# A change to a kernel

A Trainium2 kernel in raw Bass. Each change is traced through the code before it is run; then its result is given, and at the end why.

## The inputs

From the reference program:

~~~python
D_MODEL = 1024
BATCH = 1
SEQ = 1024
DEPTH = 1
HEAD_DIM = 64
GDN_HEADS = 6
GDN_DIM = GDN_HEADS * HEAD_DIM
GDN_CONV = 4
GDN_CHUNK = 64
NSA_HEADS = 6
NSA_KV_HEADS = 2
NSA_GROUP = NSA_HEADS // NSA_KV_HEADS
NSA_DIM = NSA_HEADS * HEAD_DIM
NSA_KV_DIM = NSA_KV_HEADS * HEAD_DIM
CMP_STRIDE = 16
CMP_LEN = 2 * CMP_STRIDE
SEL_BLOCK = 64
SEL_TOPK = 8
WINDOW = 512
Q_BLOCK = 128
CONV_CH = 256
CONV_WIDTH = 31
MIX_DIM = GDN_DIM + NSA_DIM + CONV_CH
D_FF = 2816
FFN_CONV = 3
ROPE_THETA = 10000.0
EPS = 1e-6
NEG = -1e30
FORCE = 1e4
SPLIT_SIZES = (GDN_DIM, GDN_DIM, GDN_DIM, GDN_DIM, GDN_HEADS, GDN_HEADS,
               NSA_DIM, NSA_KV_DIM, NSA_KV_DIM, NSA_KV_DIM, NSA_KV_DIM, NSA_KV_DIM, NSA_KV_DIM,
               3 * NSA_HEADS, 2 * CONV_CH)
IN_DIM = sum(SPLIT_SIZES)
kernel_name = "hybrid_gdn_nsa_conformer_block"
_drawn_inputs = setup_inputs
def setup_inputs(seed: int = 0) -> dict:
    key = jax.random.key(seed)
    ks = jax.random.split(key, 26)
    f32 = jnp.float32
    nrm = lambda k, shape, sc: jax.random.normal(k, shape, f32) * sc
    gain = lambda k, n: 1.0 + 0.05 * jax.random.normal(k, (DEPTH, n), f32)
    dt = jnp.exp(jax.random.uniform(ks[10], (DEPTH, GDN_HEADS), f32, math.log(1e-3), math.log(1e-1)))
    return {
        "x": jax.random.normal(ks[0], (BATCH, SEQ, D_MODEL), f32),
        "positions": (jnp.arange(SEQ, dtype=jnp.int32)[None, :]
                      + jax.random.randint(ks[1], (BATCH, 1), 0, SEQ, dtype=jnp.int32)),
        "norm_mix_pre": gain(ks[2], D_MODEL),
        "norm_mix_post": gain(ks[3], D_MODEL),
        "norm_ffn_pre": gain(ks[4], D_MODEL),
        "norm_ffn_post": gain(ks[5], D_MODEL),
        "w_in": nrm(ks[6], (DEPTH, D_MODEL, IN_DIM), D_MODEL ** -0.5),
        "w_out": nrm(ks[7], (DEPTH, MIX_DIM, D_MODEL), MIX_DIM ** -0.5),
        "gdn_conv_w": nrm(ks[8], (DEPTH, GDN_CONV, 3 * GDN_DIM), GDN_CONV ** -0.5),
        "gdn_a_log": jnp.log(jax.random.uniform(ks[9], (DEPTH, GDN_HEADS), f32, 1.0, 16.0)),
        "gdn_dt_bias": dt + jnp.log(-jnp.expm1(-dt)),
        "gdn_norm_g": gain(ks[11], HEAD_DIM),
        "nsa_cmp_wk": nrm(ks[12], (DEPTH, CMP_LEN, HEAD_DIM, HEAD_DIM), (CMP_LEN * HEAD_DIM) ** -0.5),
        "nsa_cmp_wv": nrm(ks[13], (DEPTH, CMP_LEN, HEAD_DIM, HEAD_DIM), (CMP_LEN * HEAD_DIM) ** -0.5),
        "nsa_cmp_pe_k": nrm(ks[14], (DEPTH, CMP_LEN, HEAD_DIM), 0.02),
        "nsa_cmp_pe_v": nrm(ks[15], (DEPTH, CMP_LEN, HEAD_DIM), 0.02),
        "cc_dw_w": nrm(ks[16], (DEPTH, CONV_WIDTH, CONV_CH), CONV_WIDTH ** -0.5),
        "cc_dw_b": nrm(ks[17], (DEPTH, CONV_CH), 0.02),
        "cc_ln_g": gain(ks[18], CONV_CH),
        "cc_ln_b": nrm(ks[19], (DEPTH, CONV_CH), 0.02),
        "ffn_w_up": nrm(ks[20], (DEPTH, D_MODEL, 2 * D_FF), D_MODEL ** -0.5),
        "ffn_conv_w": nrm(ks[21], (DEPTH, FFN_CONV, 2 * D_FF), FFN_CONV ** -0.5),
        "ffn_w_down": nrm(ks[22], (DEPTH, D_FF, D_MODEL), D_FF ** -0.5),
    }
def setup_inputs(seed=0):
    import zlib
    import numpy as np
    out = dict(_drawn_inputs(seed))
    spreads = {}
    factors = {'nsa_cmp_pe_k': 22.322, 'nsa_cmp_pe_v': 4.584, 'cc_dw_b': 3.027, 'cc_ln_b': 5.28}
    for name, (base, spread) in spreads.items():
        noise = np.random.default_rng([zlib.crc32(name.encode()), seed]).standard_normal(out[name].shape)
        drawn = base * np.exp(spread * noise) if base else spread * noise
        out[name] = __import__('jax').numpy.asarray(drawn.astype(out[name].dtype))
    for name, factor in factors.items():
        out[name] = (out[name] * factor).astype(out[name].dtype)
    return out
~~~

## The kernel

This version passes the check below. Parts that the changes do not touch are left out, as marked.

~~~python
import math
from contextlib import ExitStack
import numpy as np
import concourse.bass as bass
from concourse import mybir
F32 = mybir.dt.float32
BF16 = mybir.dt.bfloat16
I32 = mybir.dt.int32
ACT = mybir.ActivationFunctionType
ALU = mybir.AluOpType
AX = mybir.AxisListType
P = 128
S = 1024
D = 1024
NT = S // P
KD = D // P
HD = 64
GH = 6
GDIM = GH * HD
CH = 64
NH = 6
KV = 2
GRP = NH // KV
# ... lines 24 to 26 left out
SLC = 64
NSLC = S // SLC
TOPK = 8
# ... lines 30 to 38 left out
_W = (GDIM, GDIM, GDIM, GDIM, GH, GH, NH * HD, 128, 128, 128, 128, 128, 128, 3 * NH, 2 * CCH)
# ... lines 40 to 42 left out
TM_BLOCKS = [(C_GZ, GDIM + 2 * GH), (C_NKS, 512), (C_NQ, NH * HD + 3 * NH)]
CM_TILES = [(b, j) for b, (_, n) in enumerate(CM_BLOCKS) for j in range(n // P)]
class Regions:
    def __init__(self, arena):
        self.arena = arena
    def view(self, at, shape, dtype=F32):
# ... lines 49 to 52 left out
        if len(shape) > 1:
            names = " ".join(f"d{i}" for i in range(len(shape)))
            v = v.rearrange(f"p ({names}) -> p {names}", **{f"d{i}": n for i, n in enumerate(shape)})
        return v
def bc(ap, dim, n):
    v = ap.unsqueeze(dim)
    shape = list(v.shape)
    shape[dim] = n
    return v.broadcast_to(shape)
class Count:
    def __init__(self, sem):
        self.sem, self.n = sem, 0
    def up(self, ins):
        ins.then_inc(self.sem, 1)
        self.n += 1
        return ins
    def settle(self, eng):
        eng.wait_ge(self.sem, self.n)
def inv_freq():
    return (1.0 / (np.float32(THETA) ** (np.arange(0, HD, 2, dtype=np.float32) / np.float32(HD)))).astype(np.float32)
PC_GMIX, PC_GFFN, PC_GCONV, PC_CCW, PC_CCB, PC_LNG, PC_LNB, PC_GNG = 0, 8, 16, 52, 114, 116, 118, 120
PC_FCONV, PC_PEK, PC_PEV = 128, 128 + 3 * 2 * NF, 128 + 3 * 2 * NF + CLEN
CM_ORDER = [(0, 0), (0, 2), (0, 1), (0, 3)] + CM_TILES[4:]
CM_AFTER = [1 + max(i for i, (b, _) in enumerate(CM_ORDER) if b == n) for n in range(len(CM_BLOCKS))]
BLOCKS = CM_BLOCKS + TM_BLOCKS
NCM = len(CM_BLOCKS)
def merge(*lists):
    tagged = [((i + 0.5) / len(l), n, s) for n, l in enumerate(lists) for i, s in enumerate(l)]
    return [s for _, _, s in sorted(tagged, key=lambda x: x[:2])]
LEVELS = 6
def gdn_prepare(t):
    steps = [("A1a", t), ("A1r", t), ("A1s", t), ("A1n", t), ("A1b", t), ("A2a", t), ("A2b", t), ("A3a", t), ("A3b", t)]
    for l in range(LEVELS):
        steps.append(("M", t, l))
        if 1 <= l < LEVELS - 1:
            steps.append(("X", t, l))
        steps.append(("XT", t, l))
    return steps + [("A4", t)]
def gdn_scan(t):
    return [("B1", t, 0), ("B2", t, 0), ("B1", t, 1), ("B2", t, 1), ("B3", t), ("C1", t), ("C1r", t), ("C1s", t), ("C1n", t), ("C2", t)]
def win_blocks(t):
    return max(0, t - WINDOW // P), t + 1
def key_blocks(t, kind):
    return (0, t + 1) if kind == 0 else win_blocks(t)
def batches(t, kind):
    k0, k1 = key_blocks(t, kind)
    n = -(-(k1 - k0) // 4)
    cut = [k0 + (k1 - k0) * i // n for i in range(n + 1)]
# ... lines 101 to 125 stand in the diff
        return b1 - b0
    if step[0] == "Ns":
        k0, k1 = key_blocks(step[1], step[2])
        return k1 - k0 + 1
    return 3 if step[0] in ("Nq", "Nc1", "Nc2", "Nc3", "No") else 1 if step[0] == "Nidx" else 0
def fill_gaps(steps, fillers):
    total = sum(map(cost, steps))
    out, done, used = [], 0.0, 0
    for s in steps:
        if s == GAP:
            n = int(len(fillers) * done / total)
            out += fillers[used:n]
            used = n
        else:
            out.append(s)
            done += cost(s)
    return out + fillers[used:]
# ... lines 143 to 149 stand in the diff
    "wo_mm": ("cm_done", 15),
    "v_tp": ("h_tp", 8),
    "up_mm": ("tm_done", 24),
    "dn_mm": ("kT_done", 8),
    "dn_t": ("cc_tp", 8),
    "wo_hi": ("w_hi", 32),
    "w_sq": ("ssq", 8),
    "w_ln": ("rms", 8),
    "w_rs": ("tap0", 9),
    "v_sq": ("qkv_ready", 9),
    "v_ln": ("z_out", 8),
    "v_rs": ("kT_out", 8),
    "v_hi": ("h_hi", 8),
    "up_hi": ("w_hi", 40),
    "up_tap": ("tm_act", 24),
    "up_silu": ("cu_out", 4),
    "a_hi": ("rope_tab", 2),
    "f_sq": ("ssq", 16),
    "f_ln": ("rms", 16),
    "f_rs": ("tap0", 17),
    "dn_hi": ("w_hi", 62),
    "w_y": ("h_scaled", 8),
    "v_hn": ("h_gained", 8),
    "v_hg": ("conv_done", 9),
    "wcol": ("cat_out", 4),
    "up_c1": ("rot_mul", 16),
    "up_conv": ("cc_tok", 8),
    "y_out": ("cc_st", 8),
    "f_y": ("cc_ag", 8),
    "wo_lo": ("w_lo", 32),
    "x1": ("h_lo", 8),
    "v_lo": ("rot", 32),
    "up_lo": ("w_lo", 40),
    "up_prod": ("ident_ready", 2),
    "a_lo": ("rot", 40),
    "dn_lo": ("w_lo", 62),
    "fin": ("h_lo", 16),
    "wo_st0": ("w_st0", 128),
    "wo_st1": ("w_st1", 128),
    "wo_st2": ("w_st2", 128),
    "wo_st3": ("w_st3", 128),
    "xr_in0": ("x_in0", 32),
    "xr_in1": ("x_in1", 32),
    "up_st0": ("x_in2", 32),
# ... lines 194 to 199 left out
def build(nc, a, out, scratch):
    ctx = ExitStack()
    with ctx:
        sem_names = {}
        def sem(name):
            if name not in sem_names:
                sem_names[name] = ctx.enter_context(nc.semaphore(name))
            return sem_names[name]
# ... lines 208 to 212 left out
        psum = ctx.enter_context(nc.psum_tensor("psum", [P, 8, 512], F32))
# ... lines 214 to 222 left out
        zab = R.view(29696, [NT, GDIM + 2 * GH])
        qr = R.view(32864, [NT, GRP, KV, HD])
        vsw = R.view(35936, [NT, 2, KV * HD])
# ... lines 226 to 257 left out
        gate = small([NT, 3 * NH])
# ... lines 259 to 284 left out
        cmx, csum = small([NH]), small([NH])
        nmx, psums, coef = small([2]), small([2 * NH]), small([NH])
        pg = small([CH + 1])
        imp, rank = small([NSLC]), small([NSLC])
        selb = small([KV, NSLC])
        selT = small([KV, P], BF16)
# ... lines 291 to 338 left out
        vcbd = mix1([3, P])
# ... lines 340 to 344 left out
        qpad = mix2([KV, GRP, P])
        Pb = [mix2([S]) for _ in range(2)]
        PTs = [mix2([512]) for _ in range(2)]
        oacc = mix2([NH, HD])
        otmp = mix2([NH, HD])
        mtmp_n = otmp.rearrange("p h d -> p (h d)").rearrange("p (h c) -> p h c", h=3)
        csc = mix2([NH, CH])
# ... lines 352 to 383 left out
        tp_ps = [psum[:, 6 + s, :] for s in range(2)]
        block = ctx.enter_context(nc.Block())
        x_d, w_in = a["x"], a["w_in"]
        def conf_transpose(pe, t):
            if t == 0:
                pe.wait_ge(sem("cc_conv"), 1)
                pe.wait_ge(sem("kT_out"), NT)
            if t >= 2:
                pe.wait_ge(sem("cc_tok"), t - 1)
            for c in range(2):
                ins = pe.transpose(tp_ps[t % 2][:, c * P:(c + 1) * P], cacc[:, c, t * P:(t + 1) * P], ident)
            ins.then_inc(sem("cc_tp"), 1)
        def conf_stats(v, t):
            v.wait_ge(sem("cc_tp"), t + 1)
            v.tensor_copy(ctok[:, t], tp_ps[t % 2][:, 0:CCH]).then_inc(sem("cc_tok"), 1)
            v.wait_ge(sem("cc_tok"), t + 1)
            v.bn_stats(lnst[:, t], ctok[:, t]).then_inc(sem("cc_st"), 1)
            v.wait_ge(sem("cc_st"), t + 1)
            v.bn_aggr(lnag[:, t], lnst[:, t]).then_inc(sem("cc_ag"), 1)
        def conf_dve(v):
            v.wait_ge(sem("cc_rt"), 1)
            v.reciprocal(lnr, rstd).then_inc(sem("cc_rs"), 1)
            v.wait_ge(sem("cc_rs"), 1)
            for t in range(NT):
                v.tensor_scalar(ctok[:, t], ctok[:, t], lnag[:, t, 0:1], lnr[:, t:t + 1], ALU.subtract, ALU.mult)\
                    .then_inc(sem("cc_nrm"), 1)
        def conf_back(pe):
            for t in range(NT):
                pe.wait_ge(sem("cc_nrm"), t + 1)
                if t == 0:
                    pe.wait_ge(sem("cat_out"), 4)
                for c in range(2):
                    ins = pe.transpose(cm_ps[c][:, t * P:(t + 1) * P], ctok[:, t, c * P:(c + 1) * P], ident)
            ins.then_inc(sem("cc_bk"), 1)
        def conf_act(act):
            act.wait_ge(sem("cc_ag"), NT)
            act.activation(rstd, lnag[:, :, 1], ACT.Sqrt, bias=eps_c).then_inc(sem("cc_rt"), 1)
            act.wait_ge(sem("cc_bk"), 1)
            for c in range(2):
                act.activation(cact[:, c], cm_ps[c], ACT.Silu, scale=pcol[:, PC_LNG + c:PC_LNG + c + 1],
                               bias=pcol[:, PC_LNB + c:PC_LNB + c + 1]).then_inc(sem("cc_act"), 1)
            act.wait_ge(sem("cc_act"), 2)
            act.wait_ge(sem("tm_done"), 3 * NT)
            act.activation(mix_hi[:, 6:8, :], cact, ACT.Copy).then_inc(sem("cc_hi"), 1)
# ... lines 428 to 433 stand in the diff
            c = slice(rows.start, rows.stop)
            return dst[rows, :, c], src[rows]
        LO, HI = slice(0, CH), slice(CH, P)
        def mixer_loads(sp):
            sp.dma_start(dtb, a["gdn_dt_bias"][0].partition_broadcast(P)).then_inc(sem("gp_in"), 16)
            sp.dma_start(alog, a["gdn_a_log"][0].partition_broadcast(P)).then_inc(sem("gp_in"), 16)
            sp.wait_ge(sem("wc_zero"), 1)
            for w, dst, name in (("nsa_cmp_wk", wck, "wck_in"), ("nsa_cmp_wv", wcv, "wcv_in")):
                if dst is wcv:
                    sp.wait_ge(sem("wc_zero"), 2)
                for kv in range(KV):
                    r = slice(HD * kv, HD * kv + HD)
                    sp.dma_start(dst[r, :, HD * kv:HD * kv + HD], a[w][0].rearrange("l d e -> d l e")).then_inc(sem(name), 16)
            sp.wait_ge(sem("vc_out"), 4)
            for p, kv in ((0, 0), (1, 1), (2, 1)):
                sp.dma_start(vcbd[CH:CH + NCMP, p, HD:P], qn.rearrange("p h d -> p (h d)")[0:NCMP, P + HD * kv:P + HD * kv + HD])\
                    .then_inc(sem("vcbd_in"), 16)
        def mixer_pool(pool):
            own = Count(sem("pool_own2"))
            def fill(m, value):
                own.up(pool.memset(m, value))
            def keep(m, pattern, base, cm, fill_, op=ALU.is_ge):
                own.settle(pool)
                own.up(pool.affine_select(out=m, in_=m, compare_op=op, fill=fill_, base=base, pattern=pattern, channel_multiplier=cm))
            pool.wait_ge(sem("w_hi"), 4 * len(BLOCKS))
            pool.wait_ge(sem("w_lo"), 4 * len(BLOCKS))
            fill(ones_c, 1.0)
            fill(tri, 1.0)
            keep(tri, [[1, NSLC], [-1, NSLC]], 0, 0, 0.0, ALU.is_gt)
            for m in (maskD, negI, Ic, Ucum, SL):
                fill(m, 0.0)
            for m in (Umask, strict):
                fill(m, 1.0)
            for m in (causal, far):
                fill(m, 0.0)
            fill(cmask, 0.0)
            fill(blk_of[0:NSLC], 1.0)
            fill(nm, -1.0)
            fill(half_ones[0], 0.0)
            fill(half_ones[1], 0.0)
            fill(forced, 0.0)
            fill(scored, 1.0)
            own.settle(pool)
            for rows in (LO, HI):
# ... lines 478 to 499 left out
            keep(blk_of[0:NSLC], [[1, S]], 0, -SLC, 0.0)
            keep(blk_of[0:NSLC], [[-1, S]], SLC - 1, SLC, 0.0)
            for i in range(4):
                for half, rows in enumerate((LO, HI)):
# ... lines 504 to 519 left out
            pool.memset(vcbd, 0.0).then_inc(sem("kc_zero"), 1)
# ... lines 521 to 556 left out
            def C1(t):
                pool.wait_ge(sem("c_on"), t + 1)
                pool.tensor_tensor(on, on, zab[:, t, 0:GDIM].rearrange("p (h d) -> p h d", h=GH), ALU.mult).then_inc(sem("c_og"), 1)
# ... lines 560 to 563 left out
            def Nc1(t):
                if t == 0:
                    pool.wait_ge(sem("n_pcn"), 1)
                    pool.affine_select(out=csc, in_=csc, compare_op=ALU.is_ge, fill=0.0, base=-(CLEN - 1),
                                       pattern=[[0, NH], [-STRIDE, CH]], channel_multiplier=1).then_inc(sem("n_pc0"), 1)
# ... lines 569 to 571 left out
            def Nc3(t):
                add(t, 0)
            def Ne(t, kind):
                if kind == 0:
                    add(t, 1)
            def No(t):
# ... lines 578 to 580 left out
            run(dict(A1b=A1b, A3a=A3a, A3b=A3b, C1n=C1, C2=C2, Nc1b=Nc1, Nc3=Nc3, Ne=Ne, No=No))
        def run(steps):
            for step in MIX:
                if step[0] in steps:
                    steps[step[0]](*step[1:])
        def mixer_act(act):
# ... lines 587 to 594 left out
            act.activation(stat_c, zab[:, :, GDIM + GH:], ACT.Exp, scale=-1.0).then_inc(sem("gp_e"), 1)
# ... lines 596 to 599 left out
            for c in range(2):
                for par, rows in enumerate((LO, HI)):
# ... lines 602 to 606 left out
            for p, kv in ((0, 0), (1, 0), (2, 1)):
                act.activation(vcbd[0:NCMP, p, 0:HD], vc[:, HD * kv:HD * kv + HD], ACT.Copy).then_inc(sem("vc_out"), 1)
            act.activation(flat(qn)[0:NCMP, P:2 * P], vc, ACT.Copy).then_inc(sem("vc_out"), 1)
            act.wait_ge(sem("kcT_mm"), 1)
            act.activation(kcT, psum[:, 2, 0:CH], ACT.Copy).then_inc(sem("kcT_out"), 1)
            def A1a(t):
# ... lines 613 to 617 left out
                for i in range(2):
                    act.activation(flat(sq)[:, GDIM * i:GDIM * i + GDIM], psum[:, i, 0:GDIM], ACT.Square).then_inc(sem("g_sq"), 1)
# ... lines 620 to 624 left out
            def A2a(t):
                act.wait_ge(sem("g_t1"), 2 * t + 2)
                act.activation(kTn, psum[:, 1, 0:GDIM].rearrange("p (h c) -> p h c", h=3), ACT.Copy).then_inc(sem("g_kT"), 1)
            def A2b(t):
                act.wait_ge(sem("g_t2"), 2 * t + 2)
                ps = psum[:, 1, 0:GDIM].rearrange("p (h c) -> p h c", h=3)
                for par, rows in enumerate((LO, HI)):
                    act.activation(qTp[rows, :, par, :], ps[rows], ACT.Copy).then_inc(sem("g_qT"), 1)
            def A3a(t):
                act.wait_ge(sem("g_D"), t + 1)
                act.activation(flat(DTc), psum[:, 0, 0:GDIM], ACT.Exp).then_inc(sem("g_DT"), 1)
            def X(t, l):
                act.wait_ge(sem("g_Xm"), 4 * t + l)
                act.activation(flat(Xc), psum[:, 1, 0:GDIM], ACT.Copy).then_inc(sem("g_X"), 1)
            def XT(t, l):
                act.wait_ge(sem("g_Tm"), LEVELS * t + l + 1)
                act.activation(flat(Tc), psum[:, 0, 0:GDIM], ACT.Copy).then_inc(sem("g_Tc"), 1)
            def A4(t):
                act.wait_ge(sem("g_uwm"), 2 * t + 1)
                act.activation(flat(uu[t % 2]), psum[:, 0, 0:GDIM], ACT.Copy).then_inc(sem("g_uw"), 1)
                act.wait_ge(sem("g_uwm"), 2 * t + 2)
                act.activation(flat(nwT[t % 2]), psum[:, 1, 0:GDIM], ACT.Copy, scale=-1.0).then_inc(sem("g_uw"), 1)
            def C1(t):
                act.wait_ge(sem("b_o"), t + 1)
                if t:
                    act.wait_ge(sem("m_lo"), t)
                act.activation(flat(sq2), psum[:, 3, 0:GDIM], ACT.Square).then_inc(sem("c_sq"), 1)
            def C1s(t):
                act.wait_ge(sem("c_ss"), t + 1)
                act.activation(rs2, ss2, ACT.Ln, bias=eps_c, scale=1.0 / HD).then_inc(sem("c_ln"), 1)
                act.wait_ge(sem("c_ln"), t + 1)
                act.activation(rs2, rs2, ACT.Exp, scale=-0.5).then_inc(sem("c_rs"), 1)
            def C2(t):
                act.wait_ge(sem("c_tp"), t + 1)
                tok = slice(t * P, (t + 1) * P)
                act.activation(flat(mtmp), psum[:, 2, 0:GDIM], ACT.Copy, scale=gng).then_inc(sem("c_m"), 1)
                act.wait_ge(sem("c_m"), t + 1)
                act.activation(mix_hi[:, 0:3, tok], mtmp, ACT.Copy).then_inc(sem("c_hi"), 1)
            def Nq(t):
                act.wait_ge(sem("n_ptm"), pt_use(("Nq", t)) + 1)
                ps = psum[:, 6, 0:GDIM].rearrange("p (g c) -> p g c", g=GRP)
                act.activation(qpad[LO, 0], ps[LO], ACT.Copy).then_inc(sem("n_q"), 1)
                act.activation(qpad[HI, 1], ps[HI], ACT.Copy).then_inc(sem("n_pt"), 1)
            def Nc1(t):
                act.wait_ge(sem("n_csc"), t + 1)
                act.activation(flat(csc), flat(csc), ACT.Exp).then_inc(sem("n_cex"), 1)
# ... lines 671 to 677 stand in the diff
            def Ns(t, kind, h):
                k0, k1 = key_blocks(t, kind)
                u = s_use(t, kind, h)
                n = (k1 - k0) * P
                act.wait_ge(sem("n_mx"), u + 1)
                act.activation(Pb[u % 2][:, 0:n], psum[:, 4:6, :].rearrange("p a b -> p (a b)")[:, 0:n], ACT.Exp,
                               bias=nmx[:, u % 2:u % 2 + 1], accum_out=psums[:, NH * kind + h:NH * kind + h + 1]).then_inc(sem("n_exp"), 1)
            def NT_(t, kind, h, n):
# ... lines 686 to 692 stand in the diff
                act.activation(flat(mtmp_n), psum[:, 6, 0:GDIM], ACT.Copy).then_inc(sem("n_pt"), 1)
                act.wait_ge(sem("n_pt"), pt_use(("No", t)) + 1)
                act.activation(mix_hi[:, 3:6, tok], mtmp_n, ACT.Copy).then_inc(sem("n_hi"), 1)
            run(dict(A1a=A1a, A1s=A1s, A2a=A2a, A2b=A2b, A3a=A3a, X=X, XT=XT, A4=A4, C1=C1, C1s=C1s, C2=C2, Nq=Nq, Nc1=Nc1, Nc2=Nc2,
                     Nidx=Nidx, Ns=Ns, NT=NT_, No=No))
        def mixer_dve(v):
            flat = lambda x: x.rearrange("p h d -> p (h d)")
            own = Count(sem("dve_own2"))
            def then(ins):
                own.up(ins)
                own.settle(v)
            v.wait_ge(sem("gp_in"), 32)
            v.wait_ge(sem("mix_consts"), 1)
            v.wait_ge(sem("tm_act"), 3 * NT)
            y3 = beta.rearrange("p (t h) -> p t h", h=GH)
            then(v.tensor_tensor(y3, zab[:, :, GDIM:GDIM + GH], bc(dtb, 1, NT), ALU.add))
            v.scalar_tensor_tensor(out=stat_b, in0=beta, scalar=-1.0, in1=beta, op0=ALU.mult, op1=ALU.max).then_inc(sem("gp_abs"), 1)
            v.wait_ge(sem("gp_e"), 5)
            then(v.scalar_tensor_tensor(out=graw, in0=beta, scalar=0.0, in1=stat_a, op0=ALU.max, op1=ALU.add))
            g3 = graw.rearrange("p (t h) -> p t h", h=GH)
            v.scalar_tensor_tensor(out=g3, in0=g3, scalar=-1.0, in1=bc(alog, 1, NT), op0=ALU.mult, op1=ALU.mult).then_inc(sem("graw"), 1)
            then(v.tensor_scalar(stat_c, stat_c, 1.0, None, ALU.add))
            then(v.reciprocal(beta.rearrange("p (t h) -> p t h", h=GH), stat_c))
            then(v.tensor_scalar(gate, gate, 1.0, None, ALU.add))
            then(v.reciprocal(gate, gate))
            v.wait_ge(sem("kc_mm"), 1)
            ps = psum[0:NCMP, 0, 0:P].rearrange("p (c d) -> p c d", d=32)
            for tab, dst in ((cos_t, vn), (sin_t, on)):
                v.tensor_tensor(flat(dst)[0:NCMP, 0:P].rearrange("p (c d) -> p c d", d=32), ps, bc(tab[0:NCMP, NT], 1, 4), ALU.mult)\
                    .then_inc(sem("kc_mul"), 1)
            v.wait_ge(sem("mix_zero"), 9)
            def A1r(t):
                v.wait_ge(sem("g_sq"), 2 * t + 2)
                v.tensor_reduce(ss, sq, AX.X, ALU.add).then_inc(sem("g_ss"), 1)
            def A1n(t):
                v.wait_ge(sem("g_rs"), t + 1)
                v.scalar_tensor_tensor(out=qn, in0=psum[:, 0, 0:GDIM].rearrange("p (h d) -> p h d", h=GH), scalar=HD ** -0.5,
                                       in1=bc(rs[:, 0:GH], 2, HD), op0=ALU.mult, op1=ALU.mult).then_inc(sem("g_n"), 1)
                v.tensor_tensor(kn, psum[:, 1, 0:GDIM].rearrange("p (h d) -> p h d", h=GH), bc(rs[:, GH:], 2, HD), ALU.mult)\
                    .then_inc(sem("g_n"), 1)
            def A1b(t):
                v.wait_ge(sem("g_v"), t + 1)
                v.tensor_tensor(vb, psum[:, 0, 0:GDIM].rearrange("p (h d) -> p h d", h=GH),
                                bc(beta[:, GH * t:GH * t + GH], 2, HD), ALU.mult).then_inc(sem("g_vb"), 1)
            def A2a(t):
                v.wait_ge(sem("g_t1"), 2 * t + 2)
                ps = psum[:, 0, 0:GDIM].rearrange("p (h c) -> p h c", h=3)
                for par, rows in enumerate((LO, HI)):
                    v.tensor_copy(kbTp[rows, :, par, :], ps[rows]).then_inc(sem("g_kbT"), 1)
            def A2b(t):
                v.wait_ge(sem("g_t2"), 2 * t + 2)
                v.tensor_copy(flat(qgT[t % 2]), psum[:, 0, 0:GDIM]).then_inc(sem("g_qgT"), 1)
            def A3a(t):
                v.wait_ge(sem("g_DTs"), t + 1)
                v.wait_ge(sem("g_kk"), t + 1)
                then(v.tensor_tensor(flat(LTc), psum[:, 1, 0:GDIM], flat(DTs), ALU.mult))
# ... lines 749 to 751 left out
            def A3b(t):
# ... lines 753 to 755 left out
                v.tensor_tensor(flat(QTc), psum[:, 0, 0:GDIM], flat(DTc), ALU.mult).then_inc(sem("g_QTc"), 1)
            def M(t, l):
                v.wait_ge(sem("g_M"), LEVELS * t + l + 1)
                v.tensor_tensor(MIc, psum[:, 0, 0:GDIM].rearrange("p (h c) -> p h c", h=GH), bc(nm[:, l], 1, GH), ALU.mult)\
# ... lines 760 to 769 left out
            def B1(t, c):
# ... lines 771 to 773 left out
                v.tensor_tensor(flat(vn)[rows], psum[rows, 2, 0:GDIM], flat(uu[t % 2])[rows], ALU.add).then_inc(sem("b_vn"), 1)
                v.wait_ge(sem("b_o1"), n + 1)
                then(v.tensor_tensor(Sbd, Sbd, bc(EGL[:, t, c], 2, P), ALU.mult))
            def B2(t, c):
                n = 2 * t + c
                v.wait_ge(sem("b_dm"), n + 1)
                ps = psum[:, 2, 0:GDIM].rearrange("p (h c) -> p h c", h=3)
# ... lines 781 to 785 left out
            def C1n(t):
                v.wait_ge(sem("c_rs"), t + 1)
                v.tensor_tensor(on, psum[:, 3, 0:GDIM].rearrange("p (h d) -> p h d", h=GH), bc(rs2, 2, HD), ALU.mult).then_inc(sem("c_on"), 1)
            gates = gate.rearrange("p t (h k) -> p t h k", k=3)
            heads = lambda ap: ap.rearrange("p (h d) -> p h d", h=NH)
            def Nc1(t):
                v.wait_ge(sem("n_cm"), t + 1)
                ps = heads(psum[:, 4, 0:GDIM])
                then(v.tensor_reduce(cmx, ps, AX.X, ALU.max))
                if t:
                    v.wait_ge(sem("n_ptm"), pt_use(("Nc2", t - 1)) + 1)
                v.tensor_tensor(csc, ps, bc(cmx, 2, CH), ALU.subtract).then_inc(sem("n_csc"), 1)
            def Nc1b(t):
# ... lines 799 to 802 left out
            def Nc3(t):
# ... lines 804 to 806 left out
                v.tensor_tensor(otmp, heads(psum[:, 7, 0:GDIM]), bc(gates[:, t, :, 0], 2, HD), ALU.mult).then_inc(sem("n_ot"), 1)
            def Nr(t, kv, part):
                i4 = t - 4
                of_i, of_j = bc(imp, 1, NSLC), bc(imp, 2, NSLC)
                if part == 0:
                    pcs = csc[:, GRP * kv:GRP * kv + GRP].rearrange("p g n -> p n g")
                    if kv == 0:
# ... lines 814 to 816 left out
                elif part == 1:
# ... lines 818 to 820 left out
                elif part == 2:
# ... lines 822 to 824 left out
                else:
                    then(v.tensor_tensor(cmpg, cmpg, cmpe, ALU.add))
                    then(v.tensor_reduce(rank, cmpg, AX.X, ALU.add))
                    if kv == 0 and i4:
                        v.wait_ge(sem("n_ptm"), pt_use(("Nidx", t - 1)) + 1)
                    v.tensor_scalar(selb[:, kv], rank, float(TOPK), NEG, ALU.is_ge, ALU.mult).then_inc(sem("n_sel"), 1)
            def Ns(t, kind, h):
# ... lines 832 to 837 left out
            def Ne(t, kind):
                v.wait_ge(sem("n_exp"), s_use(t, kind, NH - 1) + 1)
                then(v.reciprocal(coef, psums[:, NH * kind:NH * kind + NH]))
                then(v.tensor_tensor(coef, coef, gates[:, t, :, 1 + kind], ALU.mult))
                v.wait_ge(sem("n_om"), 3 * t + (1 if kind else 3))
                o = heads(psum[:, 7, 0:GDIM])
                if kind:
                    if t:
                        v.wait_ge(sem("n_ptm"), pt_use(("No", t - 1)) + 1)
# ... lines 847 to 850 left out
            run(dict(A1r=A1r, A1n=A1n, A1b=A1b, A2a=A2a, A2b=A2b, A3a=A3a, A3b=A3b, M=M, XT=XT, B1=B1, B2=B2, C1r=C1r,
                     C1n=C1n, Nc1=Nc1, Nc1b=Nc1b, Nc3=Nc3, Nr=Nr, Ns=Ns, Ne=Ne))
        def mixer_pe(pe):
# ... lines 854 to 857 left out
            for i, m in enumerate((Ucum, SL, half_ones[0], half_ones[1])):
# ... lines 859 to 899 left out
            def products(bank, rhs, s):
                for c, rows in enumerate((LO, HI)):
# ... lines 902 to 905 left out
            def A3a(t):
                pe.wait_ge(sem("g_qgT"), t + 1)
                pe.wait_ge(sem("g_drhs"), t + 1)
                o = psum[:, 0, 0:GDIM].rearrange("p (h c) -> p h c", h=GH)
# ... lines 910 to 916 left out
            def M(t, l):
# ... lines 918 to 924 left out
                o = psum[:, 0, 0:GDIM].rearrange("p (h c) -> p h c", h=GH)
# ... lines 926 to 980 left out
                    ins = pe.matmul(psum[:, 3, h * HD:(h + 1) * HD], QTbd[t % 2][:, h], vn[:, h], start=False, stop=True,
                                    skip_group_check=True)
                ins.then_inc(sem("b_o"), 1)
            def C2(t):
                pe.wait_ge(sem("c_og"), t + 1)
                pe.wait_ge(sem("b_S"), 4 * t + 4)
                blocks(2, flat(on), "c_tp")
            def pt_free(step):
                u = pt_use(step)
                if u:
                    pe.wait_ge(sem("n_pt"), u)
            def Nq(t):
                pt_free(("Nq", t))
                for g in range(GRP):
                    ins = pe.transpose(psum[:, 6, g * P:(g + 1) * P], qr[:, t, g].rearrange("p k d -> p (k d)"), ident)
                ins.then_inc(sem("n_ptm"), 1)
            def Nc1(t):
                pe.wait_ge(sem("n_pt"), pt_use(("Nq", t)) + 1)
                pe.wait_ge(sem("n_q"), t + 1)
                if t:
                    pe.wait_ge(sem("n_exp"), 2 * NH * t)
                else:
                    pe.wait_ge(sem("gp_exp"), 6)
                o = psum[:, 4, 0:GDIM].rearrange("p (h c) -> p h c", h=NH)
                pe.matmul(o, identb, bc(cmask[:, t], 1, NH), start=True, stop=True, skip_group_check=True)
                for h in range(NH):
                    ins = pe.matmul(o[:, h], qpad[:, h // GRP, h % GRP], kcT, start=False, stop=True, skip_group_check=True)
                ins.then_inc(sem("n_cm"), 1)
            def Nc2(t):
                pt_free(("Nc2", t))
                pe.wait_ge(sem("n_pc0"), 1) if t == 0 else pe.wait_ge(sem("n_pcn"), t + 1)
                for p in range(3):
                    ins = pe.transpose(psum[:, 6, p * P:(p + 1) * P], csc.rearrange("p h c -> p (h c)")[:, p * P:(p + 1) * P], ident)
                ins.then_inc(sem("n_ptm"), 1)
            def o_free(n):
                t, k = divmod(n, 3)
                if k == 0 and t:
                    pe.wait_ge(sem("n_ot"), 2 * t)
                elif k == 1:
                    pe.wait_ge(sem("n_oc"), t + 1)
                elif k == 2:
                    pe.wait_ge(sem("n_ot"), 2 * t + 1)
            def Nc3(t):
                u = pt_use(("Nc2", t))
# ... lines 1025 to 1031 stand in the diff
                pe.wait_ge(sem("n_sel"), 2 * (t - 3))
                for kv in range(KV):
                    ins = pe.transpose(psum[0:NSLC, 6, kv * P:(kv + 1) * P], selb[:, kv], ident)
                ins.then_inc(sem("n_ptm"), 1)
            def Ns(t, kind, h):
                k0, k1 = key_blocks(t, kind)
                u = s_use(t, kind, h)
                kv, g = divmod(h, GRP)
                if u % (2 * NH):
                    pe.wait_ge(sem("n_exp"), u)
                else:
                    pe.wait_ge(sem("n_csc"), t + 1)
                if kind == 0 and h == 0 and t >= 4:
                    pe.wait_ge(sem("n_pt"), pt_use(("Nidx", t)) + 1)
                for c0 in range(k0, k1, 4):
                    c1 = min(c0 + 4, k1)
                    bank = 4 + (c0 - k0) // 4
                    o = psum[:, bank, 0:(c1 - c0) * P]
                    last = c1 == k1
                    sel = kind == 0 and t >= 4
                    far_c = kind == 1 and t >= WINDOW // P and c0 == k0
                    ins = pe.matmul(o, qpad[:, kv, g], kT2[:, kind, c0 * P:c1 * P], start=True, stop=True, skip_group_check=True)
                    if sel:
                        ins = pe.matmul(o, selT[0:NSLC, kv], blk_of[0:NSLC, c0 * P:c1 * P], start=False, stop=True,
                                    skip_group_check=True)
                    if far_c:
                        ins = pe.matmul(o[:, 0:P], identb, far, start=False, stop=True, skip_group_check=True)
                    if last:
                        ins = pe.matmul(o[:, (c1 - c0 - 1) * P:], identb, causal, start=False, stop=True, skip_group_check=True)
                ins.then_inc(sem("n_sm"), 1)
            def NT_(t, kind, h, n):
                step = ("NT", t, kind, h, n)
                pt_free(step)
                u = s_use(t, kind, h)
                pe.wait_ge(sem("n_exp"), u + 1)
                k0, _ = key_blocks(t, kind)
                b0, b1 = batches(t, kind)[n]
                for b in range(b0, b1):
                    ins = pe.transpose(psum[:, 6, (b - b0) * P:(b - b0 + 1) * P], Pb[u % 2][:, (b - k0) * P:(b - k0 + 1) * P], ident)
                ins.then_inc(sem("n_ptm"), 1)
            def NV(t, kind, h, n):
                u = pt_use(("NT", t, kind, h, n))
                pe.wait_ge(sem("n_pt"), u + 1)
                if h == 0 and n == 0:
                    o_free(3 * t + 2 * (1 - kind))
                k0, k1 = key_blocks(t, kind)
# ... lines 1078 to 1084 stand in the diff
                    ins.then_inc(sem("n_om"), 1)
            def No(t):
                pt_free(("No", t))
                pe.wait_ge(sem("n_acc"), 2 * t + 2)
                for p in range(3):
                    ins = pe.transpose(psum[:, 6, p * P:(p + 1) * P], flat(oacc)[:, p * P:(p + 1) * P], ident)
                ins.then_inc(sem("n_ptm"), 1)
            run(dict(A1a=A1a, A1b=A1b, A2a=A2a, A2b=A2b, A3a=A3a, A3b=A3b, M=M, X=X, XT=XT, A4=A4, B1=B1, B2=B2, B3=B3,
                     C2=C2, Nq=Nq, Nc1=Nc1, Nc2=Nc2, Nc3=Nc3, Nidx=Nidx, Ns=Ns, NT=NT_, NV=NV, No=No))
        W_ORDER = [x for t in range(NT + 1) for x in ([("W1", t)] if t < NT else []) + ([("W2", t - 1)] if t else [])]
        def wrun(steps):
            for name, t in W_ORDER:
                steps[name](t)
        def wout_loads(sp):
            for c in range(KD):
                if c < 4:
                    sp.wait_ge(sem("m_lo"), NT)
                    sp.wait_ge(sem("mn_lo"), NT)
                    sp.wait_ge(sem("b_S"), 4 * NT)
                else:
                    sp.wait_ge(*late("wo_lo", c - 3))
                if c == 4:
                    sp.dma_start(gpost_mix, a["norm_mix_post"][0].partition_broadcast(P)).then_inc(sem("gpost_in"), 16)
                sp.dma_start(wo_st[c % 4], a["w_out"][0, c * P:(c + 1) * P, :]).then_inc(late(f"wo_st{c % 4}")[0], 16)
            for t in range(2):
                sp.dma_start(xr[t], x_d[0, t * P:(t + 1) * P, :]).then_inc(late(f"xr_in{t}")[0], 16)
            for t in range(NT):
                sp.wait_ge(*late("x1", t + 1))
                sp.dma_start(scratch[t * P:(t + 1) * P, :], x1[t % 2]).then_inc(sem(f"x1_st{t % 2}"), 16)
                if t + 2 < NT:
                    sp.dma_start(xr[t % 2], x_d[0, (t + 2) * P:(t + 3) * P, :]).then_inc(late(f"xr_in{t % 2}")[0], 16)
        def wout_act(act):
            for c in range(KD):
                act.wait_ge(*late(f"wo_st{c % 4}", 16 * (c // 4 + 1)))
                act.activation(wo_hi[:, c], wo_st[c % 4], ACT.Copy).then_inc(late("wo_hi")[0], 1)
            def W1(t):
                act.wait_ge(*late("wo_mm", t + 1))
                act.activation(junk, cm_ps[t % 2], ACT.Square, accum_out=wss[:, t:t + 1]).then_inc(late("w_sq")[0], 1)
                act.wait_ge(*late("w_sq", t + 1))
                act.activation(wrs[:, t:t + 1], wss[:, t:t + 1], ACT.Ln, bias=eps_c, scale=1.0 / D).then_inc(late("w_ln")[0], 1)
                act.wait_ge(*late("w_ln", t + 1))
                act.activation(wrs[:, t:t + 1], wrs[:, t:t + 1], ACT.Exp, scale=-0.5).then_inc(late("w_rs")[0], 1)
            def W2(t):
                act.wait_ge(*late("x1", t + 1))
# ... lines 1129 to 1134 left out
                act.activation(h2_hi[:, :, t * P:(t + 1) * P], hg2[t % 2], ACT.Copy).then_inc(late("v_hi")[0], 1)
# ... lines 1136 to 1166 left out
        def three(pe, outs, lhs, rhs, first):
            for part, side in ((0, 0), (0, 1), (1, 0)):
                for o, r in zip(outs, rhs):
                    ins = pe.matmul(o, lhs[part], r[side], start=first and part == side == 0, stop=True, skip_group_check=True)
# ... lines 1171 to 1206 left out
        def up_act(act):
            def split(i, s, after):
# ... lines 1209 to 1211 left out
                act.activation(up_hi[s], up_st[s], ACT.Copy).then_inc(late("up_hi")[0], 1)
            def body(i, more):
                for s in range(2):
# ... lines 1215 to 1217 left out
                    for g in range(2):
                        act.activation(y_up[s][:, g], up_ps[s][:, g], ACT.Copy, scale=wcol[s][:, 4 + g:5 + g]).then_inc(late("up_tap")[0], 1)
# ... lines 1220 to 1224 left out
                    act.activation(act_hi[:, bass.ds(j, 1)].rearrange('p o c -> p (o c)'), prod[s], ACT.Copy).then_inc(late("a_hi")[0], 1)
# ... lines 1226 to 1316 left out
        def down_act(act):
            for n in range(2):
                def body(i, first):
                    for s in range(2):
# ... lines 1321 to 1327 left out
                        act.activation(dn_hi[s], dn_st[s], ACT.Copy).then_inc(late("dn_hi")[0], 1)
# ... lines 1329 to 1358 left out
        def down_pe(pe):
            pe.wait_ge(*late("a_lo", NF))
            pe.wait_ge(*late("up_conv", 2 * NF))
            for n in range(2):
                def step(k, s, count, place):
                    pe.wait_ge(*late("dn_lo", count))
                    for t in range(NT):
# ... lines 1366 to 1369 left out
                        if place == "last":
                            ins.then_inc(late("dn_t")[0], 1)
                    if place != "last":
                        ins.then_inc(late("dn_mm")[0], 1)
                step(0, 0, NF * n + 1, "first")
                step(1, 1, NF * n + 2, "")
                with pe.Fori(1, NF // 2 - 1) as i:
                    for s in range(2):
                        step(2 * i + s, s, 2 * i + s + 1 + NF * n, "")
                step(NF - 2, 0, NF * n + NF - 1, "")
                step(NF - 1, 1, NF * n + NF, "last")
        def h_hi(act, t):
            act.wait_ge(sem("h_gained"), t + 1)
            act.activation(hT_hi[:, :, t * P:(t + 1) * P], x_hg[t % 2], ACT.Copy).then_inc(sem("h_hi"), 1)
# ... lines 1384 to 1386 left out
        def kt_copy(act, t):
            act.wait_ge(sem("kT_done"), t + 1)
            act.activation(kT2[:, :, t * P:(t + 1) * P],
                           tp_ps[t % 2][:, 0:256].rearrange("p (w c) -> p w c", w=2), ACT.Copy).then_inc(sem("kT_out"), 1)
# ... lines 1391 to 1406 left out
        def _(sp):
# ... lines 1408 to 1437 left out
            for b, (col, n) in enumerate(BLOCKS):
# ... lines 1439 to 1453 left out
        def _(pool):
# ... lines 1455 to 1476 left out
            for b in range(len(BLOCKS)):
# ... lines 1478 to 1488 left out
                if b == NCM + 2:
                    for t in range(NT):
                        s = t % 2
                        pool.wait_ge(sem("rot_mul"), NT + t + 1)
                        vc = tmc[s].rearrange("p (k g e d) -> p k g e d", k=KV, g=GRP, e=2)
                        vs = tms[s].rearrange("p (k g e d) -> p k g e d", k=KV, g=GRP, e=2)
# ... lines 1495 to 1504 left out
        def _(act):
# ... lines 1506 to 1515 left out
            def split_hi(b):
# ... lines 1517 to 1522 left out
                for c in range(4):
# ... lines 1524 to 1526 left out
                    act.activation(wb_hi[b % 2][:, 2 * c:2 * c + 2, 0:n], wst[c][:, :, 0:n], ACT.Copy).then_inc(sem("w_hi"), 1)
# ... lines 1528 to 1534 left out
            for b in range(NCM):
                for _, j in [x for x in CM_ORDER if x[0] == b]:
                    ps = cm_ps[i % 2]
                    act.wait_ge(sem("cm_done"), i + 1)
                    if b == 0:
                        if j < 2:
                            act.activation(cacc[:, j], ps, ACT.Copy).then_inc(sem("cu_out"), 1)
# ... lines 1542 to 1545 left out
                    elif b <= 3:
                        c = 3 * (b - 1) + j
                        act.wait_ge(sem("pcol_ready"), 3)
                        act.activation(qkvT[:, c], ps, ACT.Copy,
# ... lines 1550 to 1556 left out
            for b in range(3):
                for t in range(NT):
# ... lines 1559 to 1561 left out
                    if b == 0:
                        act.activation(zab[:, t, 0:GDIM], ps[:, 0:GDIM], ACT.Silu).then_inc(sem("z_out"), 1)
                        act.activation(zab[:, t, GDIM:], ps[:, GDIM:GDIM + 2 * GH], ACT.Copy).then_inc(sem("tm_act"), 1)
                    elif b == 1:
                        act.activation(vsw[:, t], ps.rearrange("p (w c) -> p w c", w=4)[:, 1:4:2, :], ACT.Copy).then_inc(sem("tm_act"), 1)
                        if t >= 1:
                            kt_copy(act, t - 1)
                    else:
                        act.activation(gate[:, t], ps[:, 384:402], ACT.Copy).then_inc(sem("tm_act"), 1)
# ... lines 1571 to 1702 left out
        def _(pe):
# ... lines 1704 to 1715 left out
            def three(outs, lhs, rhs, first, last):
# ... lines 1717 to 1720 left out
                for o, (r_hi, r_lo) in zip(outs, rhs):
                    ins = pe.matmul(o, lhs[1], r_hi, start=False, stop=last)
# ... lines 1723 to 1795 left out
~~~

## The check

Each version is built for the chip and then run in the instruction-level simulator with its race detector on. The run must end, and the outputs must be finite and agree with the reference within bounds. A version can fail by a data race, a semaphore race, a deadlock, NaN or inf, wrong values, a read of memory that it has not written, or a refusal by the build. The simulator fills memory that was never written with NaN and refuses most reads of bytes that still belong to an earlier tile.

## Change 1, to the kernel above

~~~diff
--- before.py
+++ after.py
@@ -101,25 +101,37 @@
     return list(zip(cut, cut[1:]))
 GAP = "gap"
 RANK_PARTS = 4
-def nsa(t):
-    chosen = (t + 1) * P > TOPK * SLC
-    steps = [("Nq", t), GAP, ("Nc1", t), GAP, ("Ns", t, 1, 0), GAP, ("Nc1b", t)]
-    heads = [(kind, h) for kind in (1, 0) for h in range(NH)]
-    ranks = [("Nr", t, kv, part) for kv in range(KV) for part in range(RANK_PARTS)] if chosen else []
-    for i, (kind, h) in enumerate(heads):
-        if i + 1 < len(heads):
-            steps.append(("Ns", t) + heads[i + 1])
-        for n in range(len(batches(t, kind))):
-            steps += [("NT", t, kind, h, n), GAP, ("NV", t, kind, h, n), GAP]
-        if kind == 1 and h < 4:
-            steps += ranks[2 * h:2 * h + 2]
-        if kind == 1 and h == 4 and chosen:
-            steps += [("Nidx", t), GAP]
+def nsa():
+    heads = [(t, kind, h) for t in range(NT) for kind in (1, 0) for h in range(NH)]
+    steps = [("Nq", 0), GAP, ("Nc1", 0), GAP, ("Ns", 0, 1, 0), GAP, ("Nc1b", 0)]
+    behind = []
+    for i, (t, kind, h) in enumerate(heads):
+        chosen = (t + 1) * P > TOPK * SLC
+        last = kind == 0 and h == NH - 1
+        if not last:
+            steps.append(("Ns",) + heads[i + 1])
+            if kind == 0 and h == NH - 2 and t + 1 < NT:
+                steps.append(("Nq", t + 1))
+        cuts = batches(t, kind)
+        for n in range(len(cuts)):
+            steps += [("NT", t, kind, h, n), GAP] + behind + [GAP]
+            behind = [("NV", t, kind, h, n)]
         if h == NH - 1:
-            steps.append(("Ne", t, kind))
-            if kind == 1:
-                steps += [("Nc2", t), GAP, ("Nc3", t), GAP]
-    return steps + [GAP, ("No", t)]
+            behind.append(("Ne", t, kind))
+        if last and t + 1 < NT:
+            steps += [("Nc1", t + 1), GAP] + behind + [("Ns",) + heads[i + 1], GAP, ("Nc1b", t + 1)]
+            behind = []
+        if kind == 1:
+            if h == 0 and t:
+                steps += [GAP, ("No", t - 1)]
+            if chosen and 1 <= h < 5:
+                steps += [("Nr", t) + divmod(2 * (h - 1) + e, RANK_PARTS) for e in range(2)]
+            if h == NH - 1:
+                steps += [("Nc2", t), GAP] + behind + [GAP]
+                behind = [("Nc3", t)]
+                if chosen:
+                    steps += [("Nidx", t), GAP]
+    return steps + behind + [GAP, ("No", NT - 1)]
 def cost(step):
     if step[0] in ("NT", "NV"):
         b0, b1 = batches(step[1], step[2])[step[4]]
@@ -143,7 +155,7 @@
 GDN = gdn_prepare(0)
 for _t in range(NT):
     GDN += merge(gdn_scan(_t), gdn_prepare(_t + 1)) if _t + 1 < NT else gdn_scan(_t)
-MIX = fill_gaps([_s for _t in range(NT) for _s in nsa(_t)], GDN)
+MIX = fill_gaps(nsa(), GDN)
 def uses(kinds, upto):
     return sum(1 for s in MIX[:upto] if s[0] in kinds)
 LATE = {
@@ -428,6 +440,9 @@
         nsa_pt = [s for s in MIX if s[0] in ("Nq", "Nc2", "Nidx", "NT", "No")]
         def pt_use(step):
             return nsa_pt.index(step)
+        nsa_slot = [s for s in nsa_pt if s[0] in ("Nc2", "NT")]
+        def pts(step):
+            return PTs[nsa_slot.index(step) % 2]
         def s_use(t, kind, h):
             return 2 * NH * t + NH * (1 - kind) + h
         def bd(dst, src, rows):
@@ -671,7 +686,7 @@
             def Nc2(t):
                 u = pt_use(("Nc2", t))
                 act.wait_ge(sem("n_ptm"), u + 1)
-                act.activation(PTs[u % 2][:, 0:GDIM], psum[:, 6, 0:GDIM], ACT.Copy).then_inc(sem("n_pt"), 1)
+                act.activation(pts(("Nc2", t))[:, 0:GDIM], psum[:, 6, 0:GDIM], ACT.Copy).then_inc(sem("n_pt"), 1)
             def Nidx(t):
                 act.wait_ge(sem("n_ptm"), pt_use(("Nidx", t)) + 1)
                 act.activation(selT[0:NSLC], psum[0:NSLC, 6, 0:2 * P].rearrange("p (k c) -> p k c", k=KV), ACT.Copy).then_inc(sem("n_pt"), 1)
@@ -686,7 +701,7 @@
                 u = pt_use(("NT", t, kind, h, n))
                 b0, b1 = batches(t, kind)[n]
                 act.wait_ge(sem("n_ptm"), u + 1)
-                act.activation(PTs[u % 2][:, 0:(b1 - b0) * P], psum[:, 6, 0:(b1 - b0) * P], ACT.Copy).then_inc(sem("n_pt"), 1)
+                act.activation(pts(("NT", t, kind, h, n))[:, 0:(b1 - b0) * P], psum[:, 6, 0:(b1 - b0) * P], ACT.Copy).then_inc(sem("n_pt"), 1)
             def No(t):
                 act.wait_ge(sem("n_ptm"), pt_use(("No", t)) + 1)
                 tok = slice(t * P, (t + 1) * P)
@@ -1025,7 +1040,7 @@
                 pe.wait_ge(sem("n_pt"), u + 1)
                 o_free(3 * t + 1)
                 for p in range(3):
-                    ins = pe.matmul(psum[:, 7, p * P:(p + 1) * P], PTs[u % 2][:, p * P:(p + 1) * P], vcbd[:, p], start=True, stop=True)
+                    ins = pe.matmul(psum[:, 7, p * P:(p + 1) * P], pts(("Nc2", t))[:, p * P:(p + 1) * P], vcbd[:, p], start=True, stop=True)
                 ins.then_inc(sem("n_om"), 1)
             def Nidx(t):
                 pt_free(("Nidx", t))
@@ -1078,7 +1093,7 @@
                 b0, b1 = batches(t, kind)[n]
                 kv = h // GRP
                 for b in range(b0, b1):
-                    ins = pe.matmul(psum[:, 7, h * HD:(h + 1) * HD], PTs[u % 2][:, (b - b0) * P:(b - b0 + 1) * P],
+                    ins = pe.matmul(psum[:, 7, h * HD:(h + 1) * HD], pts(("NT", t, kind, h, n))[:, (b - b0) * P:(b - b0 + 1) * P],
                                     vsw[:, b, kind, kv * HD:kv * HD + HD], start=(h == 0 and b == k0), stop=True,
                                     skip_group_check=True)
                 if h == NH - 1 and b1 == k1:
~~~

### Trace

1. Hunks in order.
 - `nsa()` becomes one list over all t. NV, `Ne` and `Nc3` trail in `behind`. `Nq(t+1)`, `Nc1(t+1)`, `No(t-1)`, `Nr` and `Nidx` move. This touches banks 4 to 7, `qpad`, `Pb`, `PTs`, `csc`, `selT`, `oacc`, `otmp`, and semaphores n_pt, n_ptm, n_q, n_exp, n_csc, n_om, n_ot, n_oc, n_acc, n_sel.
 - `MIX` is built from `nsa()`.
 - `nsa_slot` and `pts(step)` give the `PTs` slot by counting only Nc2 and NT.
 - ACT `Nc2` and `NT_` write `pts(...)`. PE `Nc3` and `NV` read `pts(...)`. Shapes are unchanged.

2. `PTs` slots. Does ACT overwrite a slot before its NV has read it? The head loop emits NT k, NV k-1, NT k+1, NV k. ACT's write for slot use k waits `n_ptm >= u + 1`, which the transposes of NT k raise, and on PE these follow NV k-2. The Trainium skill's TensorE page states that matmuls start and complete in program order. At the kind boundary the order is NT(t,1,5,last) as use k, Nc2 as use k+1, then NV k and `Ne(t,1)`, then NT(t,0,0,0) as use k+2, then Nc3, then NV k+2. Slot k is read before use k+2 is transposed, and slot k+1 is read by Nc3 before use k+3. Writer and reader call `pts` with the same step. Closed.

3. `qpad`. Does `Nq(t+1)` overwrite queries still in use? It is appended at kind 0, h = 4, after `("Ns", t, 0, 5)`, the last user of tile t. ACT `Nq` waits for n_ptm from transposes that follow those matmuls on PE. `Nc1(t+1)` waits `n_pt >= pt_use(("Nq", t)) + 1` and n_q. Closed.

4. Banks 4 and 5. `Nc1(t+1)` now precedes the last NV of tile t. It waits `n_exp >= 2 * NH * t` with its own t, so for t+1 = 1 it waits for 12, meaning every Exp of tile 0. The next `Ns(t+1,1,0)` has u % 12 == 0 and waits `n_csc >= t + 1` after DVE has subtracted from bank 4. Closed by those two waits.

5. Bank 7. n_om must count in the order 3t+1, 3t+2, 3t+3. The list gives NV(t,1,5,last), then Nc3, then NV(t,0,5,last), which matches. `o_free` waits n_oc >= t+1 before Nc3, n_ot >= 2t+1 before NV(t,0,0,0), and n_ot >= 2(t+1) before NV(t+1,1,0,0). DVE raises n_ot in Nc3 and `Ne(t,0)`, both earlier in the list. Closed as far as printed.

6. `oacc` and `otmp`. `No(t-1)` now follows the NTs of head (t,1,0). `Ne(t-1,0)` is earlier, so its n_acc wait can be met. DVE `Ne(t,1)` waits for n_ptm of `No(t-1)`, which is also earlier. ACT's `mtmp_n` shares `otmp`; its next writer is DVE `Nc3(t)`, still after `No(t-1)`. The DVE wait lines of Nc3 are left out, but the relative order of `Ne(t-1,0)`, `No(t-1)`, `Ne(t,1)`, `Nc3(t)` is the old one.

7. `psums` and `csc`. `Ne(t,0)` reads columns 0 to 5, which are next written by Exp of Ns(t+1,0,0), far later. `csc` of t+1 is written after DVE waits for Nc2(t)'s transposes. The Nr parts run at kind 1, h = 1 to 4, before `Nc1(t+1)` on the same DVE. Closed.

8. `selT` and `Nidx`. PE `Ns` has:
 `if kind == 0 and h == 0 and t >= 4: pe.wait_ge(sem("n_pt"), pt_use(("Nidx", t)) + 1)`.
 Is `Nidx` ahead of `Ns(t,0,0)` in the list? In the old list `Nidx` was appended at kind 1, h == 4, and `Ns(t,0,0)` only on the next head, so it was ahead. In the new list the iteration for (t,1,5) begins with `steps.append(("Ns",) + heads[i + 1])`, which is `("Ns", t, 0, 0)`. `("Nidx", t)` is appended at the end of that same iteration, under `if h == NH - 1`, after the NTs and Nc2. `Ns(t,0,0)` therefore comes first.

9. Numbers for t = 4, where `chosen` is 5*128 > 512, true.
 - Tiles 0 to 3 have 1 to 4 key blocks, so one batch per head. Each puts 1 Nq, 12 NT, 1 Nc2 and 1 No in `nsa_pt`: 15 each, 60 in all. No(3) falls in head (4,1,0), already before the point of interest.
 - Nq(4) adds 1. For t = 4 both kinds cover blocks 0 to 5, so n = 2 batches. NT for heads (4,1,0) to (4,1,4) adds 10. Total 71 entries before `Ns(4,0,0)`.
 - After it come NT(4,1,5,0) at index 71, NT(4,1,5,1) at 72, Nc2(4) at 73 and Nidx(4) at 74. The wait is n_pt >= 75.

10. Can n_pt reach 75 another way? ACT raises it once per entry: in Nq by the HI copy, in Nc2, in Nidx, in NT_, and in No by the `mtmp_n` copy. Each first waits n_ptm for its entry, raised by PE transposes. Entries 71 to 74 have their transposes behind the waiting `Ns(4,0,0)` in PE's own stream, because `run` walks `MIX` in order and `fill_gaps` keeps the order of the NSA steps. n_pt stops at 71 and PE never passes the wait. The n_sel values that Nidx needs come from Nr at h = 1 to 4 and are available, but PE never gets to the Nidx transpose.

11. Could the filler steps change this? They are inserted between NSA steps on the same PE stream and only add work. They do not raise n_pt. ACT and DVE then stop behind PE in turn: ACT Ns(4,0,0) waits n_mx, which needs n_sm from the blocked PE step.

12. Weighing. Slots, `qpad`, the score banks, bank 7 and `oacc` keep their order through the printed waits, so no race is visible in tiles 0 to 3. The cycle at t = 4 holds on every schedule: PE waits for an ACT copy of a transpose that PE itself issues later. The forecast is a deadlock, met at the first selected tile.

Verdict before the run: it deadlocks (chance of passing: 2 in 100).

### Result

The version deadlocked.

~~~text
DeadlockException: Deadlock detected!
simulate(): machine quiescent with 45 timeline(s) still parked — deadlock:
  core 0 I-162: parked on SemWait { wait: SyncWait { sync_type: semaphore, id: 121, ant_name: Some("m_lo"), wait_mode: sem_ge_imm, wait_value: Some(8), wait_reg: None }, receive_overhead_ns: 0 }
  core 0 I-1881: parked on SemWait { wait: SyncWait { sync_type: semaphore, id: 198, ant_name: Some("n_mx"), wait_mode: sem_ge_imm, wait_value: Some(55), wait_reg: None }, receive_overhead_ns: 8 }
  core 0 I-3751: parked on SemWait { wait: SyncWait { sync_type: semaphore, id: 232, ant_name: Some("n_sm"), wait_mode: sem_ge_imm, wait_value: Some(55), wait_reg: None }, receive_overhead_ns: 7 }
[cut]
~~~

## Trying a fix

Steps 8 to 10 found this fault: `Nidx` follows `Ns(t,0,0)`. In the cut message, `n_mx` and `n_sm` at 55 are ACT and DVE awaiting use 54, `Ns(4,0,0)`. A repair must list `Nidx(t)` after its last `Nr`, before that `Ns`.

~~~diff
--- before.py
+++ after.py
@@ -127,9 +127,9 @@
             if chosen and 1 <= h < 5:
                 steps += [("Nr", t) + divmod(2 * (h - 1) + e, RANK_PARTS) for e in range(2)]
+            if chosen and h == 4:
+                steps += [GAP, ("Nidx", t), GAP]
             if h == NH - 1:
                 steps += [("Nc2", t), GAP] + behind + [GAP]
                 behind = [("Nc3", t)]
-                if chosen:
-                    steps += [("Nidx", t), GAP]
     return steps + behind + [GAP, ("No", NT - 1)]
 def cost(step):
~~~

`Nidx(t)` now follows `Nr(t,1,3)` and precedes `Ns(t,0,0)`, so PE issues its transpose before waiting for the copy. At t = 4 it takes index 71 and the wait becomes 72. `nsa_slot` excludes `Nidx`, so `PTs` parity is unchanged, and every use of `selT` from the previous tile is earlier on PE. The remaining risk is the moved steps from tile 4 on, whose left-out waits the deadlock hid; their printed order looks sound. Chance of passing: 90 in 100.

The patched version passed the check.

The run confirms that the deadlock is gone and that no second fault shows in the simulator; the patched version was not run on a chip. The patch cures the fault and gives up only the later place of `Nidx`. The GAPs around `Nidx` were not tested alone. In the cause, `n_sm` as DVE's wait rests on left-out lines, and PE's own wait on `n_pt` is not in the printed part of the message: it follows from the printed code. "must list `Nidx(t)` after its last `Nr`, before that `Ns`" is too strong in its first half: `Nidx(t)` listed directly ahead of `Nr(t,1,3)` would only make PE wait on `n_sel` while DVE runs that `Nr`. The second half is needed, whichever of the two steps is moved.

## Why change 1 failed

Each engine walks `MIX` in order, so a step cannot wait for one that its own stream issues later; the rule comes from the code. Before the change, `Nidx` at h == 4 stood ahead of the next iteration, which appended `Ns(t,0,0)`. A chip would hang as well (not run): the cycle is in the semaphores, and the hang page of the Trainium skill names unsatisfiable waits as a cause.

The trace in hindsight. The forecast was right. Step 8 decided it; steps 9 and 10 gave 75 against 71, and both numbers recount correctly. Step 9 has false words, "both kinds cover blocks 0 to 5": for t = 4 both kinds have the range (0, 5), blocks 0 to 4, five in all. Its n = 2 batches stands. Step 11's stop of ACT on `n_mx` is confirmed by the message. Steps 5 and 6 leaned in part on left-out DVE lines for `n_ot` and `n_oc`; the patched version keeps those orders unchanged and passed. The trace named no second fault, and the run showed none.

To carry over. When steps in one shared list are software-pipelined, compare the position of each consumer with that of every step of its own engine that its waits depend on, directly or through another engine, at each tile where the wait is active. This holds whether the consumer was moved earlier or, as here with `Nidx`, the producer was moved later.
